# A change to a kernel

A Trainium2 kernel in raw Bass. Each change is traced through the code before it is run; then its result is given, and at the end why.

## The inputs

From the reference program:

~~~python
D_MODEL = 1024
BATCH = 1
SEQ = 512
DEPTH = 1
N_MEM = 256
XATTN_HEADS = 4
XATTN_HEAD_DIM = D_MODEL // XATTN_HEADS
D_FF = 2816
GLA_HEADS = 4
GLA_DK = 64
GLA_DV = 128
GLA_KEY_W = GLA_HEADS * GLA_DK
GLA_VAL_W = GLA_HEADS * GLA_DV
GATE_RANK = 16
GATE_TAU = 16.0
CHUNK = 64
CONV_W = 512
CONV_K = 3
D_MIX = GLA_VAL_W + CONV_W
EPS = 1e-6
IN_SPLITS = (GLA_KEY_W, GLA_KEY_W, GLA_VAL_W, GLA_VAL_W, GATE_RANK, GATE_RANK,
             CONV_W, CONV_W, CONV_W)
D_IN = sum(IN_SPLITS)
DEPTH_2 = 2
N_MIXERS = 2
N_META = 16
N_HEADS = 16
QK_NOPE_DIM = 64
QK_ROPE_DIM = 32
QK_HEAD_DIM = QK_NOPE_DIM + QK_ROPE_DIM
V_HEAD_DIM = 64
Q_LORA_RANK = 384
KV_LORA_RANK = 256
ROPE_THETA = 10000.0
Q_BLOCK = 128
POOL_WINDOWS = (2, 4, 8, 16)
N_POOL_GROUPS = len(POOL_WINDOWS)
POOL_GROUP_DIM = D_MODEL // N_POOL_GROUPS
CONV_WIDTH = 3
NORM_EPS = 1e-6
N_MLA_LAYERS = len(range(0, DEPTH_2, N_MIXERS))
N_POOL_LAYERS = DEPTH_2 - N_MLA_LAYERS
_drawn_inputs = setup_inputs
def setup_inputs(seed=0):
    out = dict(first_inputs(seed))
    for name, value in second_inputs(seed + 1).items():
        if name != "x":
            out[name + "_2"] = value
    return out
def setup_inputs(seed=0):
    import zlib
    import numpy as np
    out = dict(_drawn_inputs(seed))
    spreads = {}
    factors = {'ffn1_norm': 3.031,
     'gla_norm': 5.481,
     'conv_b': 3.444,
     'xattn_norm': 8.0,
     'mem_norm': 7.861,
     'ffn2_norm': 5.431,
     'ffn_conv_b_2': 5.291}
    for name, (base, spread) in spreads.items():
        noise = np.random.default_rng([zlib.crc32(name.encode()), seed]).standard_normal(out[name].shape)
        drawn = base * np.exp(spread * noise) if base else spread * noise
        out[name] = __import__('jax').numpy.asarray(drawn.astype(out[name].dtype))
    for name, factor in factors.items():
        out[name] = (out[name] * factor).astype(out[name].dtype)
    return out
~~~

## The kernel

This version passes the check below. Parts that the changes do not touch are left out, as marked.

~~~python
from contextlib import ExitStack
import numpy as np
import concourse.bass as bass
from concourse import mybir
F32 = mybir.dt.float32
F32R = mybir.dt.float32r
U32 = mybir.dt.uint32
ALU = mybir.AluOpType
ACT = mybir.ActivationFunctionType
AX = mybir.AxisListType
P = 128
D = 1024
# ... lines 13 to 36 left out
RAW, SPLIT = 4, 2
# ... lines 38 to 121 left out
def program(nc, ctx, A, out):
# ... lines 123 to 137 left out
    ms = sb("ms", [P, S2 + 8])
# ... lines 139 to 204 left out
    att = sb("att", [P, 2, 2, S1], scope=mix_c)
# ... lines 206 to 302 left out
    PS = [ctx.enter_context(nc.psum_tensor(f"PS{i}", [P, 2, 512], F32)) for i in range(4)]
# ... lines 304 to 343 left out
    pe_mix = Signal(sem("pe_mix"))
    act_mix = Signal(sem("act_mix"))
    dve_mix = Signal(sem("dve_mix"))
# ... lines 347 to 484 left out
        at = PHASE[name] + 2 * SEVEN_PARTS[0][1] + KD
# ... lines 486 to 674 left out
    def psv(pair, blk):
        return PS[pair][:, 0, :] if blk == 1 else PS[pair][:, :, 0:width(blk) // 2]
# ... lines 677 to 684 left out
        at = LAST_AT if blk == 3 else 0
# ... lines 686 to 720 left out
    def outs_of(pair, blk):
        return [(PS[pair][:, c, 0:w], c0, w) for c, c0, w in chunks(blk)]
    def pe_norm(pe, s, pair, blk):
        pe.wait_ge(acc_done, KD * s + KD)
        for ps, c, w in outs_of(pair, blk):
            ins = nc.tensor.matmul(ps, ones, acc[:, c:c + w], start=True, stop=True)
        return ins
    def pe_square(pe, s, pair, blk, k):
        pe.wait_ge(sq_done, KD * s + k + 1)
        for ps, c, w in outs_of(pair, blk):
# ... lines 731 to 803 left out
    def dve_norm(dve, link, s, pair, blk, rc=0):
# ... lines 805 to 809 left out
        if rc:
            link(nc.vector.tensor_scalar(ms[:, w:w + rc], PS[pair][:, 1, 0:rc], 1.0 / D, EPS, ALU.mult, ALU.add))
        total = PS[3][:, 1, :] if s == S_FFN1 else psv(pair, blk)
# ... lines 813 to 873 left out
    def pe_start(pe):
        def unread(pair, times):
            for _ in range(times):
                nc.tensor.matmul(PS[pair][:, 0, 0:P], ident, ident, start=True, stop=True)
# ... lines 878 to 1009 left out
    def pe_last_rows(pe, n, pi, f0, nt):
        def turn_x(t, pair):
            for k in range(KD):
                ins = nc.tensor.transpose(PS[pair][:, k // 4, (k % 4) * P:(k % 4 + 1) * P],
# ... lines 1014 to 1037 left out
    def pe_seven(pe, z):
        c0 = z.outs
        pe.wait_ge(xf_lo, 8 * (z.inv + 1))
        for v in range(z.nt):
            a, b, c = seven_banks(z, v)
            for i, (bank_, k0, form) in enumerate(((a, 0, HALF_A), (c, None, 0), (a, None, 1), (b, 4, HALF_A), (a, None, 2),
# ... lines 1044 to 1061 left out
                for k in range(4):
# ... lines 1063 to 1067 left out
                    nc.tensor.matmul(bank_, wh, xh, start=(k == 0 and i in (0, 1, 3)), stop=False, skip_group_check=True)
                    nc.tensor.matmul(bank_, wh, xl, start=False, stop=False, skip_group_check=True)
                    ins = nc.tensor.matmul(bank_, wl, xh, start=False, stop=(k == 3), skip_group_check=True)
# ... lines 1071 to 1552 left out
    def act_out(act):
        def square(t, c):
            dve_end.wait(act, ("f", t, c))
            cs = slice(c * 512, (c + 1) * 512)
            act_end.inc(nc.scalar.activation(f_sq[:, t % 2, cs], M_tok[:, t, cs], ACT.Square, accum_out=f_sum[:, t, c:c + 1]),
                        ("q", t, c))
        def root(t):
            dve_end.wait(act, ("ms", t))
            act_end.inc(act_rsqrt(act, sd[:, t:t + 1], ms[:, t:t + 1]), ("root", t))
        def x_rows(t, pair):
            turned.wait(act, ("x_out", t))
            act_end.inc(nc.scalar.activation(by_half(out_tok[:, t, :]), PS[pair][:, :, :], ACT.Copy), ("x_out", t))
        square(0, 0)
        square(0, 1)
        root(0)
        x_rows(0, tile_pair(0))
        square(1, 0)
        square(1, 1)
        root(1)
        x_rows(1, tile_pair(1))
        square(2, 0)
        square(2, 1)
        x_rows(2, tile_pair(0))
        root(2)
        square(3, 0)
        x_rows(3, tile_pair(2))
        square(3, 1)
        root(3)
    def dve_out(dve, link):
        def added(t, c):
            turned.wait(dve, ("f", t, c))
            if t == 0 and c == 0:
                dve.wait_ge(unit_read, PHASE["cffn1"] + 48)
                dve.wait_ge(gain_row_in, 16)
            cs = slice(c * 512, (c + 1) * 512)
            dve_end.inc(nc.vector.tensor_tensor(M_tok[:, t, cs], PS[tile_pair(t)][:, c, :], M_tok[:, t, cs], ALU.add), ("f", t, c))
            dve_end.wait(dve, ("f", t, c))
            dve_end.inc(nc.vector.tensor_tensor(f_gain[:, t % 2, cs], M_tok[:, t, cs], gain_row[:, cs], ALU.mult), ("g", t, c))
        def mean(t):
            act_end.wait(dve, ("q", t, 1))
            link(nc.vector.tensor_tensor(f_sum[:, t, 2:3], f_sum[:, t, 0:1], f_sum[:, t, 1:2], ALU.add))
            dve_end.inc(nc.vector.tensor_scalar(ms[:, t:t + 1], f_sum[:, t, 2:3], 1.0 / D, EPS, ALU.mult, ALU.add), ("ms", t))
        def scale(t):
            act_end.wait(dve, ("root", t))
            newton(link, rn[:, t:t + 1], ms[:, t:t + 1], rt[:, t:t + 1], sd[:, t:t + 1])
            act_end.wait(dve, ("x_out", t))
            dve_end.wait(dve, ("g", t, 1))
        def rows_out(t, c):
            cs = slice(c * 512, (c + 1) * 512)
            nc.vector.scalar_tensor_tensor(out_tok[:, t, cs], f_gain[:, t % 2, cs], rn[:, t:t + 1], out_tok[:, t, cs],
                                           ALU.mult, ALU.add).then_inc(out_ready, 1)
        added(0, 0)
        added(0, 1)
        added(1, 0)
        mean(0)
        scale(0)
        rows_out(0, 0)
        rows_out(0, 1)
        added(1, 1)
        added(2, 0)
        mean(1)
        scale(1)
        rows_out(1, 0)
        rows_out(1, 1)
        added(2, 1)
        added(3, 0)
        mean(2)
        scale(2)
        rows_out(2, 0)
        added(3, 1)
        mean(3)
        rows_out(2, 1)
        scale(3)
        rows_out(3, 0)
        rows_out(3, 1)
    pe_mix.declare("lg", *[("kt", i) for i in range(4)], *[("ds", i) for i in range(4)],
                   ("att", 0), ("att", 1), ("o", 0), ("o", 1), ("att", 2), ("att", 3),
                   ("osum", 0), ("osum", 1), ("o", 2), ("o", 3), ("osum", 2), ("osum", 3))
    act_mix.declare("gw", "abs", "exp", "ln", "eq", "es", "ek", *[("r", j) for j in range(4)], *[("ktc", i) for i in range(4)],
                    *[("tap", j) for j in range(4)],
                    ("osq", 0), ("osq", 1), ("osd", 0), ("osd", 1), ("osq", 2), ("osq", 3), ("osd", 2), ("osd", 3))
# ... lines 1634 to 1641 stand in the diff
    SIDE = [PS[i][:, 1, :] for i in range(4)]
    MIXO_ORDER = [4, 5, 6, 7, 0, 1, 2, 3]
    def side_of(i, c):
        return SIDE[2 * (i % 2) + c % 2][:, c // 2 * GDV:(c // 2 + 1) * GDV]
    def pe_mixer(pe):
        n = PHASE["mix"]
        H, L = (lambda k: hi(k, 1)), (lambda k: lo(k, 1))
        def unit(j, ready=None, wait=True):
            pe_unit(pe, n + j, 0, FLAT[n + j], H, L, outs_of((n + j) % 4, 1), ready, wait=wait)
        unit(0, lambda k: pe.wait_ge(x_lo, KD * D_MIX + k + 1))
        pr_ = (n + 3) % 4
        pe.wait_ge(unit_read, n)
        pe_norm(pe, S_MIX, pr_, 1)
        for t in range(4):
            ins = nc.tensor.matmul(PS[pr_][:, 1, t:t + 1], acc[:, t * P:(t + 1) * P], ones[:, 0:1], start=True, stop=True)
        ins.then_inc(norm_sum, 1)
        unit(1)
        unit(2)
        pe.wait_ge(norm_ms, S_MIX + 1)
        pe.wait_ge(unit_read, n + 1)
        act_mix.wait(pe, "gw")
        dve_mix.wait(pe, "zl")
        for i in range(4):
            ins = nc.tensor.matmul(SIDE[i], gate_w[:, i * P:(i + 1) * P], zz[:, :], start=True, stop=True)
        pe_mix.inc(ins, "lg")
        unit(3)
        unit(4)
        act_mix.wait(pe, "abs")
        dve_mix.wait(pe, ("min", 3))
        for i in range(4):
            m = n + 5 + i
            s = m % SPLIT
            for kk in range(2):
                pe.wait_ge(lo_done, 2 * m + kk + 1)
                k = 2 * i + kk
                wh, wl = w_hi[:, s, kk * 512:(kk + 1) * 512], w_lo[:, s, kk * 512:(kk + 1) * 512]
                for t in range(4):
                    xh, xl = H(k)[:, t * P:(t + 1) * P], L(k)[:, t * P:(t + 1) * P]
                    nc.tensor.matmul(SIDE[t], xh, wh, start=(k == 0), stop=False)
                    nc.tensor.matmul(SIDE[t], xh, wl, start=False, stop=False)
                    ins = nc.tensor.matmul(SIDE[t], xl, wh, start=False, stop=(k == KD - 1))
            ins.then_inc(unit_summed, 1)
        pe.wait_ge(unit_read, n + 5)
        for j in range(4):
            unit(9 + j, wait=False)
        pe.wait_ge(unit_read, n + 9)
        dve_mix.wait(pe, ("kst", 1))
        for i in range(4):
            for t in range(4):
                ins = nc.tensor.transpose(SIDE[i][:, t * P:(t + 1) * P], t3[:, i, t * P:(t + 1) * P], ident)
            pe_mix.inc(ins, ("kt", i))
        for j in range(4):
            for jj in range(2 if j < 4 else 0):
                unit(13 + 2 * j + jj)
            if j == 0:
                act_mix.wait(pe, ("ktc", 3))
            elif j >= 2:
                dve_mix.wait(pe, ("state", j - 2))
            for c in (range(0, NCH - 1) if j < 2 else range(1, NCH)):
                p0 = CHUNK * (c % 2)
                for a in range(2):
                    v0 = (j % 2) * 2 * GDV + a * GDV
                    ins = nc.tensor.matmul(side_of(j, c)[GDK * a:GDK * (a + 1), :],
                                           kst_tok[p0:p0 + CHUNK, j, c // 2, GDK * a:GDK * (a + 1)],
                                           v_tok[p0:p0 + CHUNK, c // 2, v0:v0 + GDV], start=True, stop=True)
            pe_mix.inc(ins, ("ds", j))
        dve_mix.wait(pe, ("kin", 1))
        def scores(pair):
            for h in pair:
                if h < 2:
                    dve_mix.wait(pe, ("state", 2 + h))
                else:
                    dve_mix.wait(pe, ("att", h - 2))
            for d in range(2):
                for t in range(4):
                    for h in pair:
                        i, p0 = 2 * d + h // 2, GDK * (h % 2)
                        ins = nc.tensor.matmul(SIDE[2 * (h % 2) + d][:, t * P:(t + 1) * P], k_in[p0:p0 + GDK, i, t * P:(t + 1) * P],
                                               q_in[p0:p0 + GDK, i, t * P:(t + 1) * P], start=True, stop=True)
                        if d == 1 and t == 3:
                            pe_mix.inc(ins, ("att", h))
        def tiles(j, ks):
            pe_unit(pe, n + j, 0, FLAT[n + j], H, L, outs_of((n + j) % 4, 1), wait=ks[0] == 0, signal=ks[-1] == KD - 1, ks=ks)
        def out_first(at):
            m = n + W_OUT
            if at == 0:
                dve_mix.wait(pe, ("oread", 0))
                pe.wait_ge(unit_read, m - 3)
                pe.wait_ge(lo_done, 2 * (m + 1))
# ... lines 1731 to 1745 stand in the diff
                    for h, bank in zip(pair, banks):
                        i, p0 = 2 * d + h // 2, GDK * (h % 2)
                        ins = nc.tensor.matmul(bank[:, c * CHUNK:(c + 1) * CHUNK], state[p0:p0 + GDK, i, c, :],
                                               q_in[p0:p0 + GDK, i, c * CHUNK:(c + 1) * CHUNK], start=False, stop=(d == dirs[-1]),
                                               skip_group_check=True)
                        if c == NCH - 1:
                            pe_mix.inc(ins, ("o", h))
        def output_norm(h):
            act_mix.wait(pe, ("osq", h))
            dve_mix.wait(pe, ("att", 2 if h < 2 else 3))
            pe_mix.inc(nc.tensor.matmul(SIDE[h], ones, osq[h], start=True, stop=True), ("osum", h))
        unit(21)
        scores((0, 1))
        unit(22)
        tiles(23, range(2))
        outputs((0, 1))
        scores((2, 3))
        tiles(23, range(2, KD))
        tiles(24, range(2))
        output_norm(0)
        output_norm(1)
        tiles(24, range(2, KD))
# ... lines 1768 to 1773 stand in the diff
        pe.wait_ge(lo_done, 2 * (m + 2))
        for at in range(KD):
            if at == KD - 1:
                dve_mix.wait(pe, ("oread", 2))
                pe.wait_ge(unit_read, m - 1)
                pe.wait_ge(lo_done, 2 * (MIX_HELD + 1))
                for early in range(THIRD_EARLY):
                    pe_out_tile(pe, MIX_HELD, H, L, 1, early)
# ... lines 1782 to 1789 stand in the diff
            m = n + W_OUT + j
            if j == 3:
                dve_mix.wait(pe, ("oread", j))
            for k in memory_tiles(j):
                pe_memory(pe, k)
            if j == KD - 1:
                pe_memory_sum(pe)
            if j >= 3:
                pe.wait_ge(unit_read, m - 3)
                pe.wait_ge(lo_done, 2 * (m + 1))
            for at in range(THIRD_EARLY if j == 2 else 0, KD):
                pe_out_tile(pe, m, H, L, 1, at)
    def memory_tiles(j):
        return (2 * j - 4, 2 * j - 3) if 2 <= j < 6 else ()
    def pe_memory(pe, k):
        if k >= 4:
            act_x.wait(pe, ("msq", k - 4))
            dve_x.wait(pe, ("mlo", k - 4))
        for t in range(2):
            ins = nc.tensor.transpose(SIDE[k % 4][:, t * P:(t + 1) * P], mem_in[:, t, k * P:(k + 1) * P], ident)
        pe_x.inc(ins, ("mt", k))
    def pe_memory_sum(pe):
        dve_x.wait(pe, ("macc", KD - 1))
        nc.tensor.matmul(SIDE[3][:, 0:MEM], ones, m_acc[:, :], start=True, stop=True)
        for t in range(2):
            ins = nc.tensor.matmul(SIDE[3][:, MEM + t:MEM + t + 1], m_acc[:, t * P:(t + 1) * P], ones[:, 0:1],
                                   start=True, stop=True)
        pe_x.inc(ins, "msum")
    def act_memory(act, m):
        for k in memory_tiles(m):
            pe_x.wait(act, ("mt", k))
            act_x.inc(nc.scalar.activation(m_hi[:, k, :], SIDE[k % 4][:, 0:MEM], ACT.Identity, scale=G_MEM(k)), ("mhi", k))
            if k >= 2:
                dve_x.wait(act, ("macc", k - 2))
            act_x.inc(nc.scalar.activation(m_sq[:, k % 2, :], SIDE[k % 4][:, 0:MEM], ACT.Square), ("msq", k))
        if m == KD - 1:
            dve_x.wait(act, "mms")
            act_x.inc(act_rsqrt(act, m_sd[:, :], m_ms[:, :]), "msd")
    def dve_memory(dve, link, m):
        for k in memory_tiles(m):
            act_x.wait(dve, ("msq", k))
            dve_x.inc(nc.vector.scalar_tensor_tensor(m_lo[:, k, :], SIDE[k % 4][:, 0:MEM], G_MEM(k), m_hi[:, k, :].bitcast(F32),
                                                     ALU.mult, ALU.subtract), ("mlo", k))
            if k == 0:
                dve_x.inc(nc.vector.tensor_copy(m_acc[:, :], m_sq[:, 0, :]), ("macc", k))
            else:
                dve_x.wait(dve, ("macc", k - 1))
                dve_x.inc(nc.vector.tensor_tensor(m_acc[:, :], m_acc[:, :], m_sq[:, k % 2, :], ALU.add), ("macc", k))
        if m == KD - 2:
            pe_x.wait(dve, "msum")
            dve_x.inc(nc.vector.tensor_scalar(m_ms[:, :], SIDE[3][:, 0:MEM + 2], 1.0 / D, EPS, ALU.mult, ALU.add), "mms")
        if m == KD - 1:
            act_x.wait(dve, "msd")
            newton(link, m_rn[:, :], m_ms[:, :], m_rt[:, :], m_sd[:, :], lambda ins: dve_x.inc(ins, "mrn"))
    def pe_out_tile(pe, n, ahi, alo, blk, at):
        k, (sh, sl) = MIXO_ORDER[at], slot(n, 0)
        wh, wl = sh[:, k * P:(k + 1) * P], sl[:, k * P:(k + 1) * P]
        for ps, c, w in outs_of(n % 4, blk):
            nc.tensor.matmul(ps, wh, ahi(k)[:, c:c + w], start=(at == 0), stop=False)
            nc.tensor.matmul(ps, wh, alo(k)[:, c:c + w], start=False, stop=False)
            ins = nc.tensor.matmul(ps, wl, ahi(k)[:, c:c + w], start=False, stop=(at == KD - 1))
        if at == KD - 1:
            ins.then_inc(unit_summed, 1)
    osq = [o_sq[:, h % 2, :] for h in range(4)]
    OMS = [ms[:, 0:S1], ms[:, 0:S1], att[:, 0, 0, :], att[:, 1, 0, :]]
    OSD = [sd[:, 0:S1], sd[:, 0:S1], att[:, 0, 1, :], att[:, 1, 1, :]]
    def act_mixer(act):
        n = PHASE["mix"]
        hi_to(act, n + 2)
        dve_mix.wait(act, "gz")
        for p0 in (0, 32, 64):
            act.dma_start(gate_in[p0:p0 + 16, 0:256], A["gate_fwd_w"][0]).then_inc(small_in, 16)
            act.dma_start(gate_in[p0 + 16:p0 + 32, 256:512], A["gate_bwd_w"][0]).then_inc(small_in, 16)
        act_sqrt(act, S_MIX, S1 + 4)
        act.wait_ge(small_in, 96)
        act_mix.inc(nc.scalar.activation(gate_w[:, :], gate_in[:, :], ACT.Copy), "gw")
        hi_to(act, n + 4)
        pe_mix.wait(act, "lg")
        link = lambda ins: act_link(act, ins)
        gb = [column("gate_fwd_b" if i < 2 else "gate_bwd_b", 0, i % 2) for i in range(4)]
# ... lines 1870 to 1907 left out
        def root(h):
            dve_mix.wait(act, ("oms", h))
# ... lines 1910 to 1954 left out
    def dve_mixer(dve, link):
# ... lines 1956 to 2011 left out
        dve.wait_ge(unit_summed, n + 9)
        for t in range(4):
            nc.vector.tensor_scalar(v_tok[:, t, :], SIDE[t], rn[:, S1 + t:S1 + t + 1], None, ALU.mult).then_inc(unit_read, 1)
        for j in range(4):
            if j >= 2:
                act_mix.wait(dve, ("r", j - 2))
            nc.vector.tensor_tensor(mtmp[:, j % 2, :], summed(9 + j), R, ALU.mult).then_inc(unit_read, 1)
        def states(i):
            pe_mix.wait(dve, ("ds", i))
            order = range(0, NCH - 1) if i < 2 else range(NCH - 1, 0, -1)
            step = 1 if i < 2 else -1
            for at, c in enumerate(order):
                ds, to = side_of(i, c), state[:, i, c + step, :]
                if at == 0:
                    ins = nc.vector.tensor_copy(to, ds)
                else:
                    ins = nc.vector.scalar_tensor_tensor(to, state[:, i, c, :], dec[:, i, c:c + 1], ds, ALU.mult, ALU.add)
                if at == NCH - 2:
                    dve_mix.inc(ins, ("state", i))
                else:
                    link(ins)
        for j in range(4):
            nc.vector.tensor_tensor(cv[:, j, :], summed(13 + j), R, ALU.mult).then_inc(unit_read, 1)
            if j == 1:
                states(0)
        states(1)
        act_mix.wait(dve, ("r", 3))
        for j in range(4):
            if j >= 2:
                dve_mix.wait(dve, ("u", j - 2))
            nc.vector.tensor_tensor(mtmp[:, j % 2, :], summed(17 + j), R, ALU.mult).then_inc(unit_read, 1)
            dve.wait_ge(unit_read, n + 18 + j)
            dve_mix.inc(nc.vector.tensor_tensor(cu[:, j, 1:S1 + 1], mtmp[:, j % 2, :], cv[:, j, :], ALU.mult), ("u", j))
            if j == 1:
                states(2)
        states(3)
        def side_taps(j):
            act_mix.wait(dve, ("tap", j))
            link(nc.vector.scalar_tensor_tensor(cv[:, j, :], cu[:, j, 0:S1], column("conv_w", (0, 0), j), cv[:, j, :],
                                                ALU.mult, ALU.add))
            link(nc.vector.scalar_tensor_tensor(cv[:, j, :], cu[:, j, 2:S1 + 2], column("conv_w", (0, 2), j), cv[:, j, :],
                                                ALU.mult, ALU.add))
        def gated(j):
            if j >= 2:
                dve_mix.wait(dve, ("c", j - 2))
            nc.vector.tensor_tensor(mtmp[:, j % 2, :], summed(21 + j), R, ALU.mult).then_inc(unit_read, 1)
        def convolved(j):
            dve.wait_ge(unit_read, n + 22 + j)
            dve_mix.inc(nc.vector.tensor_tensor(cv[:, j, :], mtmp[:, j % 2, :], cv[:, j, :], ALU.mult), ("c", j))
        pe_mix.wait(dve, ("kt", 3))
        dve_mix.inc(nc.vector.memset(att[:, :, :, :], 0.0), "attz")
        dve_mix.wait(dve, "attz")
        def masked(h):
            pe_mix.wait(dve, ("att", h))
            if h >= 2:
                pe_mix.wait(dve, ("o", h - 2))
            for d in range(2):
                mask = const[:, (C_MF, C_MB)[d]:(C_MF, C_MB)[d] + P].bitcast(U32)
                for t in range(4):
                    ins = nc.vector.copy_predicated(att[:, h % 2, d, t * P:(t + 1) * P], mask,
                                                    SIDE[2 * (h % 2) + d][:, t * P:(t + 1) * P])
                    if not (d == 1 and t == 3):
                        link(ins)
            dve_mix.inc(ins, ("att", h))
        def lower(h):
            src = o_gla[:, h % 2, :] if h < 4 else cv[:, h - 4, :]
            dve.wait_ge(x_hi, KD * D_MIXO + MIXO_ORDER.index(h) + 1)
            nc.vector.tensor_tensor(lo(h, 1), src, hi(h, 1).bitcast(F32), ALU.subtract).then_inc(x_lo, 1)
        def mean(h):
            pe_mix.wait(dve, ("osum", h))
            dve_mix.inc(nc.vector.tensor_scalar(OMS[h], SIDE[h], 1.0 / GDV, EPS, ALU.mult, ALU.add), ("oms", h))
        def normed(h):
            act_mix.wait(dve, ("osd", h))
            newton(link, OSD[h], OMS[h], rt[:, 0:S1], OSD[h])
            if h >= 2:
                dve.wait_ge(x_lo, KD * D_MIXO + MIXO_ORDER.index(h - 2) + 1)
            dve_mix.inc(nc.vector.scalar_tensor_tensor(o_gla[:, h % 2, :], PS[(n + 21 + h) % 4][:, 0, :],
                                                       column("gla_norm", 0, h), OSD[h], ALU.mult, ALU.mult), ("oread", h))
            dve_mix.wait(dve, ("oread", h))
            dve_mix.inc(nc.vector.tensor_tensor(o_gla[:, h % 2, :], o_gla[:, h % 2, :], r_act[:, h, :], ALU.mult), ("y", h))
# ... lines 2092 to 2100 stand in the diff
        side_taps(3)
# ... lines 2102 to 2113 stand in the diff
        lower(6)
        lower(7)
        lower(0)
        lower(1)
        mean(2)
        mean(3)
        normed(2)
        lower(2)
        normed(3)
        lower(3)
        dve_out_units(dve, n + W_OUT, S_XAT, beside=lambda m: dve_memory(dve, link, m))
    VALUES_AT = {5: 0, 9: 1, 12: 2, 16: 3}
    pe_x.declare(*[("mt", k) for k in range(KD)], "msum",
                 *[y for x in range(12) for y in ([("t", x - 1)] if x else []) + [("s", x)]
                   + ([("pv", VALUES_AT[x], dt) for dt in range(2)] if x in VALUES_AT else [])],
                 ("s", 12), ("t", 11), ("s", 13), ("t", 12), ("s", 14), ("pv", 2, 0), ("pv", 2, 1), ("t", 13), ("s", 15),
                 ("t", 14), ("t", 15), ("pv", 3, 0), ("pv", 3, 1))
    act_x.declare(*[(a, k) for k in range(KD) for a in ("mhi", "msq")], "msd",
                  *[("vh", hf, t) for hf in range(2) for t in range(2)],
                  *[y for x in range(12) for y in ([("tc", x - 1)] if x else []) + [("p", x)]],
                  ("p", 12), ("tc", 11), ("p", 13), ("tc", 12), ("p", 14), ("tc", 13), ("p", 15), ("tc", 14), ("tc", 15))
    dve_x.declare(*[(a, k) for k in range(KD) for a in ("mlo", "macc")], "mms", "mrn",
                  *[y for i in range(11) for y in [("max", i)] + ([("tl", i - 1)] if i else []) + [("pn", i)]],
                  ("max", 11), ("tl", 10), ("max", 12), ("pn", 11), ("max", 13), ("tl", 11), ("pn", 12), ("max", 14), ("tl", 12),
                  ("pn", 13), ("pn", 14), ("max", 15), ("tl", 13), ("pn", 15), ("tl", 14), ("tl", 15))
    XS = [PS[0][:, 0, 0:MEM], PS[0][:, 1, 0:MEM]]
    XT = PS[1][:, 1, 0:MEM]
    XQ = [PS[1 + j % 3][:, 0, :] for j in range(KD)]
    XV = [PS[2][:, 1, :], PS[3][:, 1, :]]
    def pe_xat(pe):
        n = PHASE["xat"]
        H, L = (lambda k: hi(k, 1)), (lambda k: lo(k, 1))
        MHI, MLO = (lambda k: m_hi[:, k, :]), (lambda k: m_lo[:, k, :])
        for j in range(KD):
            pe_unit(pe, n + j, 0, FLAT[n + j], MHI, MLO, [(PS[(n + j) % 4][:, 0, 0:MEM], 0, MEM)],
                    (lambda k: dve_x.wait(pe, ("mlo", k))) if j == 0 else None)
        dve_x.wait(pe, "mrn")
        for j in range(KD):
            m = n + KD + j
            s, hf = m % SPLIT, j // 4
            for kk in range(2):
                pe.wait_ge(lo_done, 2 * m + kk + 1)
                k = 2 * (j % 4) + kk
                wh, wl = w_hi[:, s, kk * 512:(kk + 1) * 512], w_lo[:, s, kk * 512:(kk + 1) * 512]
                for t in range(2):
                    xh, xl = m_hi[:, k, t * P:(t + 1) * P], m_lo[:, k, t * P:(t + 1) * P]
                    nc.tensor.matmul(SIDE[2 * hf + t], xh, wh, start=(k == 0), stop=False)
                    nc.tensor.matmul(SIDE[2 * hf + t], xh, wl, start=False, stop=False)
                    ins = nc.tensor.matmul(SIDE[2 * hf + t], xl, wh, start=False, stop=(k == KD - 1))
            ins.then_inc(unit_summed, 1)
        n += 2 * KD
        pe.wait_ge(unit_read, n - KD)
        def score(i):
            h, t = i // 4, i % 4
            pe.wait_ge(unit_read, n + 2 * h + 2)
            if i >= 2:
                act_x.wait(pe, ("p", i - 2))
            for kk in range(2):
                ins = nc.tensor.matmul(XS[i % 2], xq[:, 2 * h + kk, t * P:(t + 1) * P], xk[:, 2 * h + kk, :],
                                       start=(kk == 0), stop=(kk == 1))
            pe_x.inc(ins, ("s", i))
        def turn(i):
            dve_x.wait(pe, ("pn", i))
            if i:
                dve_x.wait(pe, ("tl", i - 1))
            for mt in range(2):
                ins = nc.tensor.transpose(XT[:, mt * P:(mt + 1) * P], xp[:, i % 3, mt * P:(mt + 1) * P], ident)
            pe_x.inc(ins, ("t", i))
        def values(h):
            dve_x.wait(pe, ("tl", 4 * h + 3))
            if h:
                pe.wait_ge(x_lo, KD * D_XATO + 2 * h)
            for dt in range(2):
                for mt in range(2):
                    own = slice(h * XHD + dt * P, h * XHD + (dt + 1) * P)
                    vh, vl = xv_hi[:, mt, own], xv_lo[:, mt, own]
                    ph, pl = xpt_hi[:, h % 2, mt, :], xpt_lo[:, h % 2, mt, :]
                    nc.tensor.matmul(XV[dt], vh, ph, start=(mt == 0), stop=False)
                    nc.tensor.matmul(XV[dt], vh, pl, start=False, stop=False)
                    ins = nc.tensor.matmul(XV[dt], vl, ph, start=False, stop=(mt == 1))
# ... lines 2194 to 2450 left out
        at = [("k", (a, c)) for a in range(2) for c in range(2)] + [("v", (0, 1)), ("v", (2, 3)), ("v", (4,))]
# ... lines 2452 to 2459 left out
    for t in range(MH // 4):
        beside = q_jobs(2 * t + 1) + (q_jobs(2 * t + 2) + kv_jobs(t + 1) if t + 1 < MH // 4 else [])
        for i, job in zip(JOB_SLOTS if t + 1 < MH // 4 else LAST_SLOTS, beside):
# ... lines 2463 to 2466 left out
    JOBS = FIRST_JOBS + PRE_JOBS[:N_AHEAD] + [job for x in range(len(SEQ)) for job in JOB_AT[x]]
# ... lines 2468 to 2478 left out
    def job_bank(job):
        pair, c = bank_at(JOBS.index(job))
        return PS[pair][:, c, :]
    def job_ahead(job):
        at = JOBS.index(job)
# ... lines 2484 to 2692 left out
    def pe_job(pe, n, job):
# ... lines 2694 to 2700 left out
        s, bank = m % SPLIT, job_bank(job)
        if job.kind == "v":
            for i, j in enumerate(job.at[1]):
                for k in range(2):
                    c0 = (2 + k) * 2 * P
                    wh, wl = w_hi[:, s, c0:c0 + 2 * P], w_lo[:, s, c0:c0 + 2 * P]
                    for w, x, st, sp_ in ((wh, ckv_hi, k == 0, False), (wl, ckv_hi, False, False), (wh, ckv_lo, False, k == 1)):
                        ins = nc.tensor.matmul(bank[:, i * 256:(i + 1) * 256], x[:, k, j * P:(j + 1) * P], w, start=st, stop=sp_)
        else:
            _, a, c = job.at
            x_hi_, x_lo_, kt = (cq_hi, cq_lo, 3) if job.kind == "q" else (ckv_hi, ckv_lo, 2)
            for k in range(kt):
                c0 = (2 * k + a) * P
                wh, wl = w_hi[:, s, c0:c0 + P], w_lo[:, s, c0:c0 + P]
                for w, x, st, sp_ in ((wh, x_hi_, k == 0, False), (wh, x_lo_, False, False), (wl, x_hi_, False, k == kt - 1)):
                    ins = nc.tensor.matmul(bank[:, 0:CW], w, x[:, k, c * CW:(c + 1) * CW], start=st, stop=sp_)
# ... lines 2717 to 2744 left out
        at = 512 * (h % 2) if j < 4 else 0
# ... lines 2746 to 2838 left out
        for at in PROBS_FIRST:
# ... lines 2840 to 2996 left out
    def dve_mla_out(dve, link):
# ... lines 2998 to 3004 left out
        def mean(half, c):
            return nc.vector.tensor_scalar(ms[:, half], PS[SUM_PAIR][:, c, 0:CW], 1.0 / D, EPS, ALU.mult, ALU.add)
# ... lines 3007 to 3017 left out
        dve_h.inc(mean(A_HALF, 0), "msa")
# ... lines 3019 to 3042 left out
        mean(B_HALF, 1).then_inc(norm_ms, 1)
        pe_h.wait(dve, "sha")
        dve_h.inc(mean(A_HALF, 0), "msha")
# ... lines 3046 to 3065 left out
        mean(B_HALF, 1).then_inc(norm_ms, 1)
        dve.wait_ge(norm_sd, S_CF0 + 1)
        root(B_HALF)
    def dve_job(dve, n, job):
        job_wait(dve, job, n, job_summed, unit_summed)
        bank, r = job_bank(job), []
        if job.kind == "q":
            p, a, c = job.at
            cols_ = slice(c * CW, (c + 1) * CW)
            r.append(nc.vector.tensor_tensor(q4[:, (2 * p + a) % 4, cols_], bank[:, 0:CW], ct[:, cols_], ALU.mult))
        elif job.kind == "k":
            t, a, c = job.at
            cols_ = slice(c * CW, (c + 1) * CW)
            for i in range(2):
                p0 = NOPE * i
                r.append(nc.vector.tensor_tensor(k8[0:NOPE, (4 * t + 2 * a + i) % 8, cols_], bank[p0:p0 + NOPE, 0:CW],
                                                 r_kv[p0:p0 + NOPE, cols_], ALU.mult))
        else:
            t, tiles = job.at
            for i, j in enumerate(tiles):
                r.append(nc.vector.tensor_scalar(v4[:, t % 2, j, :], bank[:, i * 256:(i + 1) * 256],
# ... lines 3087 to 3104 left out
    def bank(i, c):
# ... lines 3106 to 3109 left out
    PRODUCT_BANKS = [(3, 0), (2, 0), (3, 1), (2, 1), (0, 1), (0, 0)]
    def product_bank(i):
        pair, c = PRODUCT_BANKS[i % 6]
        return PS[pair][:, c, 0:QW[i // KD]]
# ... lines 3114 to 3120 left out
    def pe_join_down(pe, h0):
        n, nt = N_DOWN, PARTS[-1][1]
        def half(j, c, ks=None, ready=None):
            return pe_unit(pe, n + j, 0, FLAT[n + j], lambda k: h_hi[:, k, :], lambda k: h_lo[:, k, :],
                           [(bank(down_pair(j), c), QA.stop * c, QW[c])], ready, signal=False, wait=False, ks=ks)
        def sum_a(k):
            if k == nt - 1:
                dve_q.wait(pe, ("aa", KD - 1))
                pe_q.inc(nc.tensor.matmul(bank(3, 0), ones, acc[:, QA], start=True, stop=True), "sa")
# ... lines 3130 to 3147 left out
    def keep_busy(times, pair=0):
        for _ in range(times):
            nc.tensor.matmul(PS[pair][:, 1, 0:P], ident, ident, start=True, stop=True)
# ... lines 3151 to 3154 left out
    def pe_join(pe):
# ... lines 3156 to 3187 left out
        def square_a(k):
            act_q.wait(pe, ("qa", k))
            pe_q.inc(column_sum(bank(1, 0), SQA[k], k), ("sx", k))
        def square_b(k):
            pe.wait_ge(sq_done, KD * S_POOL + k + 1)
            column_sum(bank(1, 1), SQB[k % 5], k).then_inc(acc_done, 1)
# ... lines 3194 to 3254 left out
        (first_out, _, wa), (second_out, at, wb) = outs_of(3, 3)
# ... lines 3256 to 3436 left out
    def dve_join(dve, link, n_down):
        n = N_DOWN
        def add_half(j, c):
# ... lines 3440 to 3445 left out
            ins = nc.vector.tensor_tensor(M[:, j, q], bank(down_pair(j), c), M[:, j, q], ALU.add)
# ... lines 3447 to 3458 left out
        def mean(q, src):
            return nc.vector.tensor_scalar(ms[:, q], src, 1.0 / D, EPS, ALU.mult, ALU.add)
# ... lines 3461 to 3544 left out
        dve_q.inc(mean(QA, bank(3, 0)), "msa")
# ... lines 3546 to 3570 left out
        mean(QB, PS[0][:, 0, 0:QW[1]]).then_inc(norm_ms, 1)
# ... lines 3572 to 3575 left out
        for k in range(KD + 2):
            post_b(1, k, QB, G_FPOST[0], low_b)
            if k == 8:
                pe_q.wait(dve, ("sx", KD - 1))
                dve_q.inc(mean(QA, bank(1, 0)), "mspa")
        dve.wait_ge(acc_done, KD * (S_POOL + 1))
        mean(QB, bank(1, 1)).then_inc(norm_ms, 1)
# ... lines 3583 to 3601 left out
        dve_q.inc(mean(LA, half_a), "msppa")
        dve.wait_ge(acc_done, KD * (S_POOLP + 1))
        mean(QB, half_b).then_inc(norm_ms, 1)
# ... lines 3605 to 3635 left out
        add = lambda i: link(nc.vector.tensor_tensor(total, total, SQD[i], ALU.add))
# ... lines 3637 to 3738 left out
~~~

## The check

Each version is built for the chip and then run in the instruction-level simulator with its race detector on. The run must end, and the outputs must be finite and agree with the reference within bounds. A version can fail by a data race, a semaphore race, a deadlock, NaN or inf, wrong values, a read of memory that it has not written, or a refusal by the build. The simulator fills memory that was never written with NaN and refuses most reads of bytes that still belong to an earlier tile. The race detector takes semaphore waits and drains, with what follows from them, as order. Queue order serves between TensorE's matmuls and transposes, except in the row-tile case below; on another engine it does not order a compute instruction's write after an earlier compute instruction's read, whatever the distance. It also counts as data races, when nothing orders them, two engines on one PSUM bank and 32-partition quadrant, reads included; two matmuls from different row tiles of one tiling mode into one bank and quadrant; and two Pool instructions in which different Q7 cores both read or both write the same 16 partitions, the cores being counted from each operand's start partition. A wait on an engine's compute instruction covers its earlier compute instructions. Most reads of SBUF or PSUM bytes last written under another tensor's name are refused, padding included.

## Change 1, to the kernel above

~~~diff
--- before.py
+++ after.py
@@ -1634,8 +1634,8 @@
     dve_mix.declare("gz", "zl", *[("min", i) for i in range(4)], "scan", "diff", ("qin", 0), ("qin", 1), ("kst", 0), ("kst", 1),
                     ("kin", 0), ("kin", 1), ("state", 0), ("state", 1),
                     ("u", 0), ("u", 1), ("state", 2), ("u", 2), ("u", 3), ("state", 3),
-                    "attz", ("att", 0), ("att", 1), ("c", 0), ("c", 1), ("att", 2), ("att", 3), ("c", 2),
-                    ("oms", 0), ("oread", 0), ("y", 0), ("oms", 1), ("oread", 1), ("y", 1), ("c", 3), ("oms", 2),
+                    "attz", ("att", 0), ("att", 1), ("c", 0), ("c", 1), ("att", 2), ("att", 3), ("oms", 0), ("c", 2),
+                    ("oread", 0), ("y", 0), ("oms", 1), ("oread", 1), ("y", 1), ("c", 3), ("oms", 2),
                     ("oms", 3), ("oread", 2), ("y", 2), ("oread", 3), ("y", 3))
     W_OUT = 25
     THIRD_EARLY = 5
@@ -1731,15 +1731,15 @@
             pe.wait_ge(x_lo, KD * D_MIXO + at + 1)
             pe_out_tile(pe, m, H, L, 1, at)
         def outputs(pair):
-            for h in pair:
+            banks = [PS[(n + 21 + h) % 4][:, 0, :] for h in pair]
+            for h, bank in zip(pair, banks):
                 pe.wait_ge(unit_read, n + 22 + h)
                 dve_mix.wait(pe, ("att", h))
-            banks = [PS[(n + 21 + h) % 4][:, 0, :] for h in pair]
-            for d in range(2):
-                for t in range(4):
-                    for h, bank in zip(pair, banks):
+                for d in range(2):
+                    for t in range(4):
                         nc.tensor.matmul(bank[:, t * P:(t + 1) * P], v_tok[:, t, h * GDV:(h + 1) * GDV],
-                                         att[:, h % 2, d, t * P:(t + 1) * P], start=(d == 0 and t == 0), stop=False, skip_group_check=True)
+                                         att[:, h % 2, d, t * P:(t + 1) * P], start=(d == 0 and t == 0), stop=False,
+                                         skip_group_check=True)
             for c in range(NCH):
                 dirs = [d for d in range(2) if (c if d == 0 else NCH - 1 - c)]
                 for d in dirs:
@@ -1768,6 +1768,7 @@
         outputs((2, 3))
         for t in range(3):
             out_first(t)
+        output_norm(2)
         m = n + W_OUT
         dve_mix.wait(pe, ("oread", 1))
         pe.wait_ge(unit_read, m - 2)
@@ -1782,8 +1783,8 @@
             pe.wait_ge(x_lo, KD * D_MIXO + at + 1)
             for j in range(1 if at < 3 else 0, 2):
                 pe_out_tile(pe, m + j, H, L, 1, at)
-            if at in (1, 2):
-                output_norm(at + 1)
+            if at == 0:
+                output_norm(3)
         pe.wait_ge(mem_loaded, 16)
         dve_mix.wait(pe, ("oms", 3))
         for j in range(2, KD):
@@ -2092,9 +2093,9 @@
         gated(0)
         masked(0)
         masked(1)
+        gated(1)
         side_taps(0)
         side_taps(1)
-        gated(1)
         convolved(0)
         convolved(1)
         side_taps(2)
@@ -2102,12 +2103,12 @@
         masked(2)
         masked(3)
         gated(2)
+        mean(0)
         convolved(2)
-        mean(0)
         normed(0)
         mean(1)
+        gated(3)
         normed(1)
-        gated(3)
         lower(4)
         convolved(3)
         lower(5)
~~~

### Trace

1. Hunks in diff order.
   - `dve_mix.declare`: ("oms", 0) now stands before ("c", 2).
   - `outputs(pair)`: the unit_read and ("att", h) waits and the eight v_tok matmuls now run per head. They touch banks `PS[(n + 21 + h) % 4][:, 0, :]`, v_tok and att.
   - PE: `output_norm(2)` is added after `out_first(2)`. It uses SIDE[2] and osq[2].
   - PE: the `at in (1, 2)` norms become `output_norm(3)` at `at == 0`. It uses SIDE[3].
   - DVE: `gated(1)` moves before `side_taps(0)`. It uses mtmp slot 1 and unit_read.
   - DVE: `mean(0)` moves before `convolved(2)`, and `gated(3)` before `normed(1)`.

2. Does the declared DVE order match the issued order? After ("att", 3), the DVE code runs:
   - `gated(2)`, with no dve_mix increment
   - `mean(0)` ("oms", 0)
   - `convolved(2)` ("c", 2)
   - `normed(0)` ("oread", 0), ("y", 0)
   - `mean(1)` ("oms", 1)
   - `gated(3)`, none
   - `normed(1)` ("oread", 1), ("y", 1)
   - `convolved(3)` ("c", 3)
   - `mean(2)` ("oms", 2) and so on.

   The declaration reads "oms" 0, "c" 2, "oread" 0, "y" 0, "oms" 1, "oread" 1, "y" 1, "c" 3, "oms" 2. The two agree entry by entry. Earlier, masked(0) and masked(1) give "att" 0 and 1, then convolved gives "c" 0 and 1; `gated(1)` adds none.

3. PE declaration: ("osum", 0), ("osum", 1), ("o", 2), ("o", 3), ("osum", 2), ("osum", 3). The issued order is norms 0 and 1, outputs((2,3)), norm 2, norm 3. Within outputs, the "o" increments come at c == 7, where dirs is [0] only, for h then h+1. The order holds.

4. `outputs((0, 1))`, h = 0: the wait is unit_read n+22 (gated(0) has read unit 21) and ("att", 0). The matmuls write bank (n+21)%4. Meanwhile DVE may still run gated(1), reading bank (n+22)%4. Is that a bank conflict? It is a different pair, so a different bank. For h = 1 the waits are unit_read n+23 and ("att", 1) before bank (n+22)%4 is written. For (2, 3), h = 2 writes bank (n+23)%4 after unit_read n+24, while gated(3) may read (n+24)%4. That bank is written only after unit_read n+25.

5. Accumulation flags: each bank gets one `start=(d == 0 and t == 0)` matmul. It clears the bank's bits, the t = 1..3 writes overwrite their own columns, and d = 1 adds. Each head has its own bank, so h = 1's start does not reach h = 0's bits; the Trainium skill's PSUM page puts the zero region at one 2 KiB bank. The state matmuls still follow all v_tok matmuls. The row tiles at partitions 0 and 64 go to different banks, one per head, as p0 depends only on h.

6. att reuse: masked(2) overwrites att slot 0 after `pe_mix.wait(dve, ("o", 0))`. "o" 0 is still incremented after every v_tok matmul of both heads.

7. `gated(1)` moved: it writes mtmp[:, 1, :]. The earlier readers of that slot are ACT's "r" 3 and the DVE multiply ("u", 3). Does anything order the write after the latter's read, now that the side_taps links come later? states(3) runs after ("u", 3), and its `link(ins)` calls plus `dve_mix.wait(dve, "attz")` cover the earlier DVE instructions. "r" 3 is waited for by name. side_taps touch cu and cv, not mtmp. convolved(0) and convolved(1) wait for unit_read n+22 and n+23, so the fresh products are ordered.

8. Can gated(1) start late and block? It needs unit 22. PE issues unit(21), scores((0,1)) (state 2 and 3 waits), then unit(22), before outputs. masked(0) and masked(1) need only the scores. No cycle arises.

9. `mean(0)` before `convolved(2)`: it waits for ("osum", 0), which needs ACT's ("osq", 0) and ("att", 2). DVE has passed masked(2). Could ACT stand at a hi copy waiting for ("c", 2) before it issues osq 0? Those ACT lines are left out. The printed PE lines restrict the possibility: out_first uses the same `H` slots that `tiles(24, range(2, KD))` reads, and that call is issued after output_norm(0) and output_norm(1), which wait for osq 0 and 1. A hi copy into slots 4 to 7 has to follow unit 24, hence follow osq 0 and 1. The cycle does not form.

10. ms: mean(0) writes ms[:, 0:512]. convolved(2) reads mtmp slot 0 and cv, written by gated(2), and waits for unit_read n+24. mean(1) overwrites ms after normed(0) has waited for ("osd", 0) and for its own ("oread", 0), which covers the newton reads. Unchanged.

11. `gated(3)` before `normed(1)`: it waits for ("c", 1) before rewriting mtmp slot 1, and `summed(24)` needs tiles(24, ...). PE reaches those after osq 0, osq 1 and "att" 2 or earlier, none of which waits on DVE's mean(1) or normed(1). mean(1) needs osum 1, issued before tiles(24, 2..7). Nothing circular. convolved(3) waits for unit_read n+25. R is not written by normed(0), whose outputs are sd, rt and o_gla.

12. `output_norm(2)` added: it waits for ("osq", 2) and ("att", 3). SIDE[2] was last read by masked(3) with d = 0, covered by "att" 3. SIDE[3] was read by masked(3), d = 1, likewise covered. osq 2 follows osd 1 on ACT, which needs "oms" 1. osd 1, lower(4) to lower(6) and "o" 2 all come without any later PE signal. The PE tiles between the old and new positions raise no semaphore, since `ins.then_inc(unit_summed, 1)` fires only at at == 7. So ACT cannot have depended on them.

13. `output_norm(3)` at at == 0 comes after tile m+1, which wrote bank (n+26)%4 block 0; SIDE[3] is block 1 of PS[3]. Only norm 2 lies between outputs((2,3)) and the out_first calls' successor. mean(2) writes OMS[2] = att[:, 0, 0, :] after osum 2, and PE's att reads precede that matmul. The `act_mix` order puts osq 3 before osd 2; osq 3 needs osum 1 and "o" 3, which PE both gives before norm 3. The oread 2 wait at at == 7 comes after both norms, so normed(2) can finish.

14. The removed slack: the old norms came after the oread 1 wait. Norm 2 no longer does, but it uses neither that bank nor o_gla. The memory transposes into SIDE[0..3] still wait for ("oms", 3), which follows the reads of SIDE[2] and SIDE[3].

15. Weighing: no fault was found. The riskiest new access is mean(0) ahead of ("c", 2), with ACT's order unseen; it is closed by `tiles(24, range(2, KD))` standing after `output_norm(1)`. The next is gated(1)'s write to mtmp slot 1, closed by the links of states(3). The forecast is that the version passes.

Verdict before the run: it passes the check (chance of passing: 88 in 100).

### Result

The version passed the check. It also gave the right result on a Trainium2 chip.

## Why change 1 passed

A near version failed with a data race:

~~~text
RaceCondition: Single-core race (core 0)
WRITE(ms) without proper synchronization with prior op WRITE(ms) which is DVE instruction #474, but this WRITE is only synchronized with DVE instructions through #472.
Prior Instruction I-22320 : DVE TensorScalarPtr wait:S[pe_mix]>=16 out=[dt.float32@ms_set:[[536, 128], [1, 512]]] in=[dt.float32@PS0_set+512:[[1024, 128], [1, 512]], 0.0078125, 0.000001] op0=AluOpType.mult reverse0=False op1=AluOpType.add reverse1=False apply_transpose=False is_tensor_scalar_addr=False is_scalar_tensor_tensor=False is_tensor_tensor_scan=False negate_second_output=False  update:S[dve_mix]++1
[cut]
~~~

From that version to this one:

~~~diff
--- before.py
+++ after.py
@@ -1635,6 +1635,6 @@
                     ("kin", 0), ("kin", 1), ("state", 0), ("state", 1),
                     ("u", 0), ("u", 1), ("state", 2), ("u", 2), ("u", 3), ("state", 3),
-                    "attz", ("att", 0), ("att", 1), ("c", 0), ("c", 1), ("att", 2), ("att", 3), ("c", 2),
-                    ("oms", 0), ("oms", 1), ("oread", 0), ("y", 0), ("oread", 1), ("y", 1), ("c", 3), ("oms", 2),
+                    "attz", ("att", 0), ("att", 1), ("c", 0), ("c", 1), ("att", 2), ("att", 3), ("oms", 0), ("c", 2),
+                    ("oread", 0), ("y", 0), ("oms", 1), ("oread", 1), ("y", 1), ("c", 3), ("oms", 2),
                     ("oms", 3), ("oread", 2), ("y", 2), ("oread", 3), ("y", 3))
     W_OUT = 25
@@ -2104,8 +2104,8 @@
         masked(3)
         gated(2)
+        mean(0)
         convolved(2)
-        mean(0)
+        normed(0)
         mean(1)
-        normed(0)
         gated(3)
         normed(1)
~~~

The easiest place to break was `ms[:, 0:S1]`, because `OMS = [ms[:, 0:S1], ms[:, 0:S1], ...]` gives heads 0 and 1 the same bytes. In this version `normed(0)` stands between `mean(0)` and `mean(1)`. It waits for `("osd", 0)`, which ACT gives after `root(0)` has waited for `("oms", 0)`. Its Newton step then reads `ms`, and `dve_mix.wait(dve, ("oread", 0))` completes that before `mean(1)` writes.

The near version ran `mean(0)`, `mean(1)`, `normed(0)`. The message names the prior write: `S[pe_mix]>=16` is `("osum", 0)` (1 + 4 + 4 + 2 + 2 + 2 + 1 = 16), the source is PS0 at +512, which is SIDE[0], and 0.0078125 is 1/128. That is `mean(0)`, DVE #474. The later write is likely `mean(1)`, synchronized only through #472. Its own wait, `("osum", 1)`, needs `("osq", 1)`, which ACT declares before `("osd", 0)`, so it does not cover `mean(0)`. `normed(0)` would also have read head 1's mean from `ms` (not run).

The deciding rule comes from the check: queue order on DVE does not order these accesses, while waits do. The right result on the chip fits this but does not test the rule, since the near version's chip result is not shown.

The trace in hindsight. Step 10 decided it: it names the overwrite of `ms` by `mean(1)` and closes it with ("osd", 0) and ("oread", 0), the order the near version lacked. Step 15 ranked another access as riskiest.

One false step. Step 13 says "Only norm 2 lies between outputs((2,3)) and the out_first calls' successor"; `out_first(0)`, `out_first(1)` and `out_first(2)` lie there too. Its conclusion stands.

Step 9 rests on left-out ACT lines: that a hi copy "has to follow unit 24" was inferred from the PE side. Step 7's ACT reader of mtmp behind "r" 3 is also left out. The pass settles both doubts for the check: no deadlock and no race there.

To carry over. When per-head steps on VectorE are reordered, look up which heads alias one scratch slice (here `OMS[0]` and `OMS[1]`), and check that the first head's last reader has completed, by a wait, before the next head's write.
